# A change to a kernel

A Trainium2 kernel in Tile for eight cores. Each change is traced through the code before it is run; then its result is given, and at the end why.

## The inputs

From the reference program:

~~~python
D_MODEL = 2048
BATCH = 1
SEQ = 256
DEPTH = 1
HEAD_DIM = 64
N_NSA_HEADS = D_MODEL // (2 * HEAD_DIM)
N_NSA_KV = N_NSA_HEADS // 4
NSA_HPG = N_NSA_HEADS // N_NSA_KV
N_SB_HEADS = D_MODEL // (4 * HEAD_DIM)
N_FOX_HEADS = D_MODEL // (4 * HEAD_DIM)
MIX_WIDTH = (N_NSA_HEADS + N_SB_HEADS + N_FOX_HEADS) * HEAD_DIM
CMP_LEN = 32
CMP_STRIDE = 16
SLC_LEN = 64
SLC_TOPK = 8
WINDOW = 512
Q_BLOCK = 128
N_GROUPS = 4
EXPERTS_PER_GROUP = 4
N_EXPERTS = N_GROUPS * EXPERTS_PER_GROUP
INNER_TOPK = 2
D_FF_EXPERT = D_MODEL // 8
ALPHA = (2 * DEPTH) ** 0.25
BETA_INIT = (8 * DEPTH) ** -0.25
EPS = 1e-5
NEG_BIG = -1e30
SEL_BONUS = 1e6
NSA_Q_W = N_NSA_HEADS * HEAD_DIM
NSA_KV_W = N_NSA_KV * HEAD_DIM
SB_W = N_SB_HEADS * HEAD_DIM
FOX_W = N_FOX_HEADS * HEAD_DIM
PROJ_SIZES = (NSA_Q_W, NSA_KV_W, NSA_KV_W, NSA_KV_W, NSA_KV_W, NSA_KV_W, NSA_KV_W, 3 * N_NSA_HEADS, SB_W, SB_W, SB_W, FOX_W, FOX_W, FOX_W, N_FOX_HEADS)
V_PARTS = (2, 4, 6, 10, 13)
F32 = jnp.float32
~~~

The reference program's inputs, by name, type and shape, before any split over the cores:

~~~text
x: bfloat16 [1, 256, 2048]
w_in: bfloat16 [1, 2048, 5688]
cmp_pos_k: bfloat16 [1, 32, 64]
cmp_w1_k: bfloat16 [1, 32, 64, 64]
cmp_w2_k: bfloat16 [1, 64, 64]
cmp_pos_v: bfloat16 [1, 32, 64]
cmp_w1_v: bfloat16 [1, 32, 64, 64]
cmp_w2_v: bfloat16 [1, 64, 64]
fox_forget_bias: bfloat16 [1, 8]
norm_nsa: bfloat16 [1, 1024]
norm_sb: bfloat16 [1, 512]
norm_fox: bfloat16 [1, 512]
w_out: bfloat16 [1, 2048, 2048]
ln1_g: bfloat16 [1, 2048]
ln1_b: bfloat16 [1, 2048]
router_group_w: bfloat16 [1, 2048, 4]
router_group_b: bfloat16 [1, 4]
router_expert_w: bfloat16 [1, 2048, 16]
router_expert_b: bfloat16 [1, 16]
expert_w_gate: bfloat16 [1, 16, 2048, 256]
expert_w_up: bfloat16 [1, 16, 2048, 256]
expert_w_down: bfloat16 [1, 16, 256, 2048]
ln2_g: bfloat16 [1, 2048]
ln2_b: bfloat16 [1, 2048]
~~~

## The kernel

This version passes the check below. Parts that the changes do not touch are left out, as marked.

~~~python
import contextlib
import numpy as np
import ml_dtypes
from concourse import mybir, bass
BF = mybir.dt.bfloat16
F32 = mybir.dt.float32
ACT = mybir.ActivationFunctionType
ALU = mybir.AluOpType
AX = mybir.AxisListType
GROUP = [list(range(8))]
ALPHA = 2.0 ** 0.25
EPS = 1e-5
NEG = -1e30
CORES = ("core_a", "core_b", "hbm")
C_NQ, C_CK, C_CV, C_SK, C_SV, C_WK, C_WV, C_NG = 0, 1024, 1280, 1536, 1792, 2048, 2304, 2560
C_SBQ, C_SBK, C_SBV, C_FQ, C_FK, C_FV, C_FF = 2608, 3120, 3632, 4144, 4656, 5168, 5680
def input_shard_spec():
    return {
        "w_out": (None, None, CORES),
        "fox_forget_bias": (None, CORES),
        "norm_sb": (None, CORES),
        "norm_fox": (None, CORES),
        "expert_w_gate": (None, CORES, None, None),
        "expert_w_up": (None, CORES, None, None),
        "expert_w_down": (None, None, None, CORES),
    }
def _consts():
    p = np.arange(128)
    ident = np.eye(128)
# ... lines 30 to 42 left out
    iota1 = np.tile(np.arange(1, 129)[None, :], (128, 1))
# ... lines 44 to 59 left out
def kernel(tc, ins, outs):
# ... lines 61 to 66 left out
    V, S, T, G = nc.vector, nc.scalar, nc.tensor, nc.gpsimd
    D = nc.sync
# ... lines 69 to 71 left out
    pid = nc.sync.partition_id()
    grp = pid // 2
    par = pid % 2
    with contextlib.ExitStack() as st:
        pool = st.enter_context(tc.sbuf_pool(name="sb", bufs=1))
        pp = st.enter_context(tc.psum_pool(name="ps", bufs=2))
        st.enter_context(tc.manual_schedule(engines={mybir.EngineType.PE, mybir.EngineType.DVE, mybir.EngineType.Activation, mybir.EngineType.Pool}))
        def sb(shape, dt, name, tag=None):
            return pool.tile(shape, dt, name=name, tag=tag or name)
        def ps(shape, dt, tag):
            return pp.tile(shape, dt, name=tag, tag=tag)
# ... lines 83 to 85 left out
        D.dma_start(out=xs[:, :, 0:1024], in_=x_v[:, :, 0:1024])
        D.dma_start(out=cb[:, 0:128], in_=cb_d[:, 0:128])
        ident = cb[:, 0:128]
# ... lines 89 to 96 left out
        onesb = sb([128, 128], BF, "onesb")
        zb = sb([128, 512], BF, "zb")
        V.memset(zb[:], 0.0)
        def warm(n, N=256):
            wt = ps([128, 512], F32, "pp")
            for _ in range(n):
                T.matmul(wt[:, 0:N], zb[:, 0:128], zb[:, 0:N], start=True, stop=True)
        warm(18)
        validf = sb([128, 2], F32, "validf")
        epst = sb([128, 1], F32, "epst")
        hTv = sb([64, 4, 32], BF, "hTv")
        G.memset(hTv[:], 0.0)
# ... lines 109 to 115 left out
        G.memset(onesb[:], 1.0 / 1024)
        G.memset(epst[:], EPS)
        sgn = sb([2, 1], F32, "sgn")
        G.memset(sgn[:], 1.0)
        G.memset(sgn[0:1, :], -1.0)
        identf, f_one = cf[:, 0:128], cf[:, 128:256]
        b_nl = cb[:, 512:640]
        b_none = none_t[:]
        b_u1 = u1[:]
        def wdma(t_ap, cols, off):
            D.dma_start(out=t_ap, in_=w_in[:, :, bass.ds(off, cols)])
        w_q = sb([128, 16, 256], BF, "w_q", "wq")
        for half in range(2):
            if half:
                D.dma_start(out=xs[:, :, 1024:2048], in_=x_v[:, :, 1024:2048])
            D.dma_start(out=w_q[:, 8 * half:8 * half + 8], in_=w_in[:, 8 * half:8 * half + 8, bass.ds(C_NQ + grp * 256, 256)])
        D.dma_start(out=cb[:, 128:], in_=cb_d[:, 128:])
        G.tensor_copy(cf[:, 0:128], ident)
        G.tensor_copy(u1[:, 0:128], cb[:, 384:512])
        G.tensor_copy(validf[:], cb[:, 800:802])
        w_k = sb([128, 16, 64], BF, "w_k")
        wdma(w_k[:], 64, C_SK + par * 512 + grp * 64)
        qT = sb([67, 4, 256], BF, "qT")
        kT = sb([67, 256], BF, "kT")
        kcT = sb([67, 16], BF, "kcT")
        qF = sb([64, 256], BF, "qF")
        kF = sb([64, 256], BF, "kF")
        D.dma_start(out=qT[64:67].rearrange("p h t -> p (h t)"), in_=sl_d[bass.ds(pid, 1), :, :].rearrange("a r c -> (a r) c"))
        D.dma_start(out=kT[64:67, :], in_=aug_d[:, 0:256])
        D.dma_start(out=kcT[64:67, :], in_=aug_d[:, 256:272])
        def wload2(off0, off1, name, tag):
            t = sb([128, 16, 128], BF, name, tag)
            wdma(t[:, :, 0:64], 64, off0)
            wdma(t[:, :, 64:128], 64, off1)
            return t
        posr = sb([32, 2, 64], BF, "posr")
        for i, s in enumerate("kv"):
            D.dma_start(out=posr[:, i, :], in_=ins["cmp_pos_" + s][0])
        w_c = wload2(C_CK + grp * 64, C_CV + grp * 64, "w_c", "wt0")
        cw1 = sb([128, 2, 16, 64], BF, "cw1")
        cw2 = sb([64, 2, 64], BF, "cw2")
        for i, s in enumerate("kv"):
            for half in range(2):
                D.dma_start(out=cw1[half * 64:half * 64 + 64, i, :, :],
                            in_=ins["cmp_w1_" + s][0, half * 16:half * 16 + 16].rearrange("l d e -> d l e"))
            D.dma_start(out=cw2[:, i, :], in_=ins["cmp_w2_" + s][0])
        w_v1 = sb([128, 16, 80], BF, "w_v1")
        wdma(w_v1[:, :, 0:64], 64, C_SV + par * 512 + grp * 64)
        wdma(w_v1[:, :, 64:76], 12, C_NG + grp * 12)
        wdma(w_v1[:, :, 76:77], 1, C_FF + pid)
        fb = sb([128, 1], BF, "fb")
        D.dma_start(out=fb[:], in_=ins["fox_forget_bias"][0].partition_broadcast(128))
        own = sb([128, 34], F32, "own")
        D.dma_start(out=own[:], in_=own_d[bass.ds(pid, 1), :].rearrange("a c -> (a c)").partition_broadcast(128))
        ngr = sb([8, 128], BF, "ngr")
        D.dma_start(out=ngr[:], in_=ins["norm_nsa"][0].rearrange("(k p) -> k p", p=128))
        lgo = sb([2, 128], BF, "lgo")
        D.dma_start(out=lgo[:], in_=ins["ln1_g"][0, bass.ds(pid * 256, 256)].rearrange("(j p) -> j p", j=2))
        w_sb = wload2(C_SBQ + pid * 64, C_SBK + pid * 64, "w_sb", "wt1")
        w_f = wload2(C_FQ + pid * 64, C_FK + pid * 64, "w_f", "wt2")
        w_v2 = sb([128, 16, 128], BF, "w_v2", "wt3")
        wdma(w_v2[:, :, 0:64], 64, C_SBV + pid * 64)
        wdma(w_v2[:, :, 64:128], 64, C_FV + pid * 64)
        ngc = sb([128, 1], BF, "ngc")
        D.dma_start(out=ngc[0:64, :], in_=ins["norm_sb"][0].rearrange("(p o) -> p o", o=1))
        D.dma_start(out=ngc[64:128, :], in_=ins["norm_fox"][0].rearrange("(p o) -> p o", o=1))
        w_o = sb([128, 2, 8, 256], BF, "w_o")
        wo_d = ins["w_out"][0]
        D.dma_start(out=w_o[:, 0], in_=wo_d[0:1024].rearrange("(r p) c -> p r c", p=128))
        def gate_dma(t_ap, src_ap):
            G.tensor_copy(t_ap, src_ap)
        xT = sb([128, 16, 256], BF, "xT", "big1")
        def xtrans(kq):
            pt = ps([128, 4, 256], BF, "pt")
            for j in range(4):
                k = kq * 4 + j
                for tt in range(2):
                    T.transpose(pt[:, j, tt * 128:(tt + 1) * 128], xs[:, tt, k * 128:(k + 1) * 128], ident)
            V.tensor_copy(xT[:, kq * 4:kq * 4 + 2, :], pt[:, 0:2])
            S.copy(xT[:, kq * 4 + 2:kq * 4 + 4, :], pt[:, 2:4])
        xtrans(0)
        xtrans(1)
        warm(8)
        def projT(w, M=128, c0=0):
            acc = ps([128, 256], F32, "pp")
            for k in range(16):
                T.matmul(acc[0:M, :], w[:, k, c0:c0 + M], xT[:, k, :], start=(k == 0), stop=(k == 15))
            return acc
        def projN(w, c0, N, acc, tts=(0, 1)):
            for tt in tts:
                for k in range(16):
                    T.matmul(acc[:, tt, 0:N], xT[:, k, tt * 128:(tt + 1) * 128], w[:, k, c0:c0 + N], start=(k == 0), stop=(k == 15))
        def projK(w, acc, ks):
            for k in ks:
                T.matmul(acc[:], w[:, k, :], xT[:, k, :], start=(k == 0), stop=(k == 15))
        aq = [ps([128, 256], F32, "pp") for _ in range(2)]
# ... lines 212 to 218 left out
        for i in range(2):
            V.tensor_scalar(qT[0:64, 2 * i], aq[i][0:64], 0.125, None, op0=ALU.mult)
            S.mul(qT[0:64, 2 * i + 1], aq[i][64:128], 0.125)
        a = projT(w_k, 64)
        S.copy(kT[0:64], a[0:64])
        nm = sb([128, 2, 4], F32, "nm")
        rs = sb([128, 2, 4], F32, "rs")
        def score_mm(pr):
            sA = ps([128, 2, 256], F32, "sc")
            sB = ps([128, 2, 128], F32, "sc")
            for h in range(2):
                hh = 2 * pr + h
                T.matmul(sA[:, h, :], qT[:, hh, 128:256], kT[:, :], start=True, stop=False)
                T.matmul(sA[:, h, 128:256], ident, causal, start=False, stop=True)
            for h in range(2):
                hh = 2 * pr + h
                T.matmul(sB[:, h, :], qT[:, hh, 0:128], kT[:, 0:128], start=True, stop=False)
                T.matmul(sB[:, h, :], ident, causal, start=False, stop=True)
            return sA, sB
        def score_max(pr, sA, sB):
            V.reduce_max(nm[:, 1, 2 * pr:2 * pr + 2], sA[:], axis=AX.X, negate=True)
            V.reduce_max(nm[:, 0, 2 * pr:2 * pr + 2], sB[:], axis=AX.X, negate=True)
            return sb([128, 6, 128], BF, f"P{pr}")
        def exp_a(pr, P, sA):
            for h in range(2):
                hh = 2 * pr + h
                S.activation(P[:, 2 + 2 * h:4 + 2 * h, :].rearrange("p a b -> p (a b)"), sA[:, h, :], ACT.Exp, bias=nm[:, 1, hh:hh + 1], accum_out=rs[:, 1, hh:hh + 1])
        def exp_b(pr, P, sB):
            for h in range(2):
                hh = 2 * pr + h
                S.activation(P[:, h, :], sB[:, h, :], ACT.Exp, bias=nm[:, 0, hh:hh + 1], accum_out=rs[:, 0, hh:hh + 1])
        def ptrans(pr, P):
            ptp = ps([128, 6, 128], BF, "pt")
            for i in range(6):
                T.transpose(ptp[:, i, :], P[:, i, :], ident)
            return ptp, sb([128, 6, 128], BF, f"PT{pr}")
        posT = sb([128, 32], F32, "posT")
        pst = ps([128, 32], BF, "pt")
        T.transpose(pst[:], posr[:].rearrange("l i d -> l (i d)"), ident[0:32, 0:32])
        ac = ps([128, 256], F32, "pp")
# ... lines 259 to 276 left out
        pn = ps([128, 10], BF, "pt")
        T.transpose(pn[:, 0:8], ngr[:], ident[0:8, 0:8])
        T.transpose(pn[:, 8:10], lgo[:], ident[0:2, 0:2])
        ngn = sb([128, 8], F32, "ngn")
        gof = sb([128, 2], F32, "gof")
        hk = ps([128, 256], F32, "po")
# ... lines 283 to 302 left out
        a = ps([128, 2, 256], F32, "pp")
# ... lines 304 to 343 left out
        for tt in range(2):
            for h in range(4):
                o = sC[:, tt, h, 0:15]
                T.matmul(o, qT[:, h, tt * 128:(tt + 1) * 128], kcT[:, 0:15], start=True, stop=False)
                T.matmul(o, ident, cmask[:, tt * 16:tt * 16 + 15], start=False, stop=True)
        cm = sb([128, 2, 4], F32, "cm")
        cs = sb([128, 2, 4], F32, "cs")
        ce = sb([128, 2, 4, 15], F32, "ce")
        V.reduce_max(cm[:], sC[:, :, :, 0:15], axis=AX.X)
        V.tensor_tensor(ce[:], sC[:, :, :, 0:15], cm[:].unsqueeze(3).to_broadcast([128, 2, 4, 15]), op=ALU.subtract)
        S.activation(ce[:], ce[:], ACT.Exp)
        pv = ps([128, 2, 2, 2, 64], F32, "po")
        for pr in range(2):
            PT = PTs[pr]
# ... lines 358 to 362 left out
        on = sb([128, 2, 4, 64], F32, "on")
        for pr in range(2):
            hs = slice(2 * pr, 2 * pr + 2)
            V.tensor_tensor(on[:, :, hs], pv[:, pr], rs[:, :, hs].unsqueeze(3).to_broadcast([128, 2, 2, 64]), op=ALU.mult)
        V.tensor_copy(pc[:, :, :, 0:15], ce[:])
        V.reduce_sum(cs[:], ce[:], axis=AX.X)
        V.reciprocal(cs[:], cs[:])
        V.tensor_tensor(cs[:], cs[:], gtv[:, :, :, 0], op=ALU.mult)
        V.tensor_tensor(cs[:], cs[:], validf[:].unsqueeze(2).to_broadcast([128, 2, 4]), op=ALU.mult)
        sF = ps([128, 384], F32, "po")
        for i_ in range(2):
            nb = [nlh[:, i_, t_:t_ + 1].to_broadcast([128, 128]) for t_ in range(2)]
            T.matmul(sF[:, 128:384], nb[0], b_u1, start=(i_ == 0), stop=False)
            T.matmul(sF[:, 256:384], nb[1], b_u1[:, 0:128], start=False, stop=False)
            T.matmul(sF[:, 0:128], nb[0], b_u1[:, 0:128], start=False, stop=False)
        T.matmul(sF[:, 0:128], ident, causal, start=False, stop=False)
        T.matmul(sF[:, 256:384], ident, causal, start=False, stop=False)
        aS = ps([128, 256], F32, "pp")
        projK(w_sb, aS, range(0, 4))
        pcT = sb([128, 2, 128], BF, "pcT")
        ptc = ps([128, 2, 128], BF, "pt")
        for tt in range(2):
            T.transpose(ptc[:, tt, :], pc[:, tt].rearrange("p h n -> p (h n)"), ident)
        S.copy(pcT[:], ptc[:])
        projK(w_sb, aS, range(4, 10))
        poc = ps([128, 2, 4, 64], F32, "po")
        for tt in range(2):
            T.matmul(poc[:, tt].rearrange("p h d -> p (h d)"), pcT[:, tt, :], vc[:].rearrange("p h d -> p (h d)"), start=True, stop=True)
        projK(w_sb, aS, range(10, 16))
        obn = sb([128, 2, 256], BF, "obn")
        oc = sb([128, 2, 4, 64], F32, "oc")
        V.tensor_tensor(oc[:], poc[:], cs[:].unsqueeze(3).to_broadcast([128, 2, 4, 64]), op=ALU.mult)
        V.tensor_tensor(obn[:].rearrange("p t (h d) -> p t h d", h=4), oc[:], on[:], op=ALU.add)
        qS = sb([64, 256], BF, "qS")
        kS = sb([64, 256], BF, "kS")
        S.mul(qS[:], aS[0:64], 0.125)
        S.copy(kS[:], aS[64:128])
        aF = ps([128, 256], F32, "pp")
        projK(w_f, aF, range(0, 6))
        zA = ps([128, 384], F32, "sc")
        T.matmul(zA[:, 0:256], kS[:, 0:128], qS[:, :], start=True, stop=False)
        T.matmul(zA[:, 0:128], ident, strict_t, start=False, stop=True)
        T.matmul(zA[:, 256:384], kS[:, 128:256], qS[:, 128:256], start=True, stop=False)
        T.matmul(zA[:, 256:384], ident, strict_t, start=False, stop=True)
        sp = sb([128, 384], F32, "sp")
        sa = sb([128, 384], F32, "sa")
        S.activation(sa[:], zA[:], ACT.Abs)
        S.activation(sa[:], sa[:], ACT.Exp, scale=-1.0)
        S.activation(sa[:], sa[:], ACT.Ln, bias=1.0)
        mine1a = sb([128, 2, 256], BF, "mine1a")
        ev1a = sb([128, 8, 2, 256], BF, "ev1a", "big2")
# ... lines 414 to 417 left out
        AG = "R p f -> S p R f"
        wgu = [sb([128, 16, 512], BF, f"wgu{e}") for e in range(2)]
        def egate(e, i, q, gate):
            gate_dma(wgu[e][0:1, 8 * q, 256 * i:256 * i + 1], gate)
        def eload(e, i, q):
            src = ins[("expert_w_gate", "expert_w_up")[i]][0, e].rearrange("(k p) c -> p k c", p=128)
            D.dma_start(out=wgu[e][:, 8 * q:8 * q + 8, 256 * i:256 * i + 256], in_=src[:, 8 * q:8 * q + 8])
        with tc.collective(replica_groups=GROUP, shared_outs=[ev1a[:], ev1b[:]], sems=2) as cc:
            pot = ps([128, 2, 256], BF, "pt")
            for ch in range(2):
                for tt in range(2):
                    T.transpose(pot[:, ch, tt * 128:(tt + 1) * 128], obn[:, tt, ch * 128:(ch + 1) * 128], ident)
            V.tensor_copy(mine1a[:], pot[:])
            inc = cc.remote_dma_broadcast_einops(ev1a[:].rearrange("p r t c -> p r (t c)"), mine1a[:].rearrange("p t c -> p (t c)"), remote_sem=cc.sems[0], repeat=AG)
            cc.wait_inc(cc.sems[0], inc, acquire=[ev1a[:]])
            gate_dma(w_o[0:1, 1, 0, 0:1], mine1a[0:1, 0, 0:1])
            gate_dma(w_o[64:65, 1, 0, 0:1], mine1a[64:65, 0, 0:1])
            for k in range(5):
                V.tensor_scalar(w_o[:, 0, k], w_o[:, 0, k], ngn[:, k:k + 1], None, op0=ALU.mult)
            for k in range(5, 8):
                S.mul(w_o[:, 0, k], w_o[:, 0, k], ngn[:, k:k + 1])
            projK(w_f, aF, range(6, 16))
            V.scalar_tensor_tensor(sp[:], zA[:], 0.0, sa[:], op0=ALU.max, op1=ALU.add)
            sph = sb([128, 2, 384], BF, "sph")
            V.tensor_copy(sph[:, 0], sp[:])
            V.tensor_scalar(qF[:], aF[0:64, :], 0.125, None, op0=ALU.mult)
            S.copy(kF[:], aF[64:128, :])
            V.tensor_tensor(sph[:, 1], sp[:], sph[:, 0], op=ALU.subtract)
            zB = ps([128, 384], F32, "sc")
            T.matmul(zB[:, 0:256], kS[:, 0:128], qS[:, :], start=True, stop=False)
            T.matmul(zB[:, 256:384], kS[:, 128:256], qS[:, 128:256], start=False, stop=False)
            for c_ in (0, 256):
                T.matmul(zB[:, c_:c_ + 128], ident, strict_t, start=False, stop=False)
            av2 = ps([128, 2, 256], F32, "pp")
            v2 = sb([128, 2, 128], BF, "v2")
            projN(w_v2, 0, 128, av2, (0,))
            V.tensor_copy(v2[:, 0], av2[:, 0, 0:128])
            T.matmul(sF[:, 0:128], qF[:, 0:128], kF[:, 0:128], start=False, stop=False)
            T.matmul(sF[:, 128:384], qF[:, 128:256], kF[:, :], start=False, stop=True)
            for i_ in range(2):
                T.matmul(zB[:, 0:256], b_nl, sph[:, i_, 0:256], start=False, stop=False)
# ... lines 459 to 462 left out
            PF = sb([128, 3, 128], BF, "PF")
# ... lines 464 to 467 left out
            V.tensor_copy(ngf[:], ngc[:])
            S.activation(PF[:, 1:3, :].rearrange("p a b -> p (a b)"), sF[:, 128:384], ACT.Exp, bias=fm[:, 1:2], accum_out=fs[:, 1:2])
            S.activation(PF[:, 0, :], sF[:, 0:128], ACT.Exp, bias=fm[:, 0:1], accum_out=fs[:, 0:1])
            S.activation(aT[:], zB[:], ACT.Exp)
            xa = sb([128, 2, 256], F32, "xa")
            nsum = sb([128, 4, 512], BF, "nsum")
            nsq = sb([128, 4, 512], BF, "nsq")
            e1 = ev1a[:].rearrange("p (g b) t c -> p g b (t c)", b=2)
            for g_ in (2, 3):
                G.tensor_tensor(nsum[:, g_], e1[:, g_, 0], e1[:, g_, 1], op=ALU.add)
            V.tensor_tensor(nsum[:, 0:2], e1[:, 0:2, 0], e1[:, 0:2, 1], op=ALU.add)
            S.activation(nsq[:, 0:2], nsum[:, 0:2], ACT.Square)
            def v2b(ks):
                for k in ks:
                    T.matmul(av2[:, 1, 0:128], xT[:, k, 128:256], w_v2[:, k, :], start=(k == 0), stop=(k == 15))
            v2b(range(0, 10))
            ptf = ps([128, 3, 128], BF, "pt")
            for i in range(3):
                T.transpose(ptf[:, i, :], PF[:, i, :], ident)
            v2b(range(10, 16))
            PFT = sb([128, 3, 128], BF, "PFT")
            V.tensor_copy(PFT[:], ptf[:])
            V.reciprocal(fs[:], fs[:])
            V.tensor_copy(v2[:, 1], av2[:, 1, 0:128])
            pof = ps([128, 2, 64], F32, "po")
            pos_ = ps([128, 2, 64], F32, "po")
            T.matmul(pos_[:, 0, :], aT[:, 0:128], v2[:, 0, 0:64], start=True, stop=True)
            T.matmul(pos_[:, 1, :], aT[:, 128:256], v2[:, 0, 0:64], start=True, stop=False)
# ... lines 496 to 504 left out
            for sg_ in range(2):
                for tt in range(2):
                    S.activation(junk[:], ob[:, tt, 64 * sg_:64 * sg_ + 64], ACT.Square, scale=512.0 ** -0.5, accum_out=st1[:, tt * 2 + sg_:tt * 2 + sg_ + 1])
            warm(2)
            pob = ps([128, 256], BF, "pt")
            for tt in range(2):
                T.transpose(pob[:, tt * 128:(tt + 1) * 128], ob[:, tt, :], ident)
            V.tensor_scalar(mine1bb, pob[:], ngf[:], None, op0=ALU.mult)
            inc = cc.remote_dma_broadcast_einops(ev1b[:], mine1b[:], remote_sem=cc.sems[1], repeat=AG)
            cc.wait_inc(cc.sems[1], inc, acquire=[ev1b[:]])
# ... lines 515 to 517 left out
            egate(0, 1, 1, mine1bb[0:1, 0:1])
        D.dma_start(out=w_o[0:64, 1], in_=wo_d[1024:1536].rearrange("(r p) c -> p r c", p=64))
        xo = sb([128, 2, 256], BF, "xo")
        D.dma_start(out=xo[:], in_=x_v[:, :, bass.ds(pid * 256, 256)])
        D.dma_start(out=w_o[64:128, 1], in_=wo_d[1536:2048].rearrange("(r p) c -> p r c", p=64))
        gbr = sb([32, 128], BF, "gbr")
        gpk = sb([128, 2, 16], BF, "gpk")
# ... lines 525 to 530 left out
        eload(0, 0, 0)
        D.dma_start(out=rgw[:], in_=ins["router_group_w"][0].rearrange("(p k) c -> p k c", p=128))
        D.dma_start(out=rew[:], in_=ins["router_expert_w"][0].rearrange("(p k) c -> p k c", p=128))
        D.dma_start(out=gpk[:, 0, :], in_=ins["ln1_g"][0].rearrange("(p k) -> p k", p=128))
        D.dma_start(out=gpk[:, 1, :], in_=ins["ln1_b"][0].rearrange("(p k) -> p k", p=128))
        D.dma_start(out=ow[:, :, 0:4], in_=ins["router_group_w"][0, bass.ds(pid * 256, 256)].rearrange("(j p) c -> p j c", j=2))
        D.dma_start(out=ow[:, :, 4:20], in_=ins["router_expert_w"][0, bass.ds(pid * 256, 256)].rearrange("(j p) c -> p j c", j=2))
        D.dma_start(out=gbr[0:16, :], in_=ins["ln1_g"][0].rearrange("(k p) -> k p", p=128))
        D.dma_start(out=gbr[16:32, :], in_=ins["ln1_b"][0].rearrange("(k p) -> k p", p=128))
        D.dma_start(out=rb[:, 0:4], in_=ins["router_group_b"][0].partition_broadcast(128))
        D.dma_start(out=rb[:, 4:20], in_=ins["router_expert_b"][0].partition_broadcast(128))
        for i, nm_ in enumerate(("ln1_g", "ln1_b", "ln2_g")):
            D.dma_start(out=lno[:, i, :], in_=ins[nm_][0, bass.ds(pid * 256, 256)].partition_broadcast(128))
        gb2 = sb([2, 2048], BF, "gb2")
        D.dma_start(out=gb2[0:1, :], in_=ins["ln2_g"][0].unsqueeze(0))
        D.dma_start(out=gb2[1:2, :], in_=ins["ln2_b"][0].unsqueeze(0))
        for e, i, q in ((0, 0, 1), (0, 1, 0), (0, 1, 1)):
            eload(e, i, q)
        nsv = nsum[:].rearrange("p g (t c) -> p (g t) c", c=256)
        nqv = nsq[:].rearrange("p g (t c) -> p (g t) c", c=256)
        V.tensor_tensor(nsq[:, 2:4], nsum[:, 2:4], nsum[:, 2:4], op=ALU.mult)
        xoT = ps([128, 2, 256], BF, "pt")
        for j in range(2):
            for tt in range(2):
                T.transpose(xoT[:, j, tt * 128:(tt + 1) * 128], xo[:, tt, j * 128:(j + 1) * 128], ident)
        S.mul(xa[:], xoT[:], ALPHA)
        m0 = ps([128, 2, 256], F32, "pt")
        def m0mm(j):
            for k in range(8):
                T.matmul(m0[:, j, :], w_o[:, 0, k, j * 128:(j + 1) * 128], nsv[:, k, :], start=(k == 0), stop=(k == 7))
        m0mm(0)
        ssn = ps([128, 256], F32, "po")
        for k in range(8):
            T.matmul(ssn[:], onesb[:], nqv[:, k, :], start=(k == 0), stop=(k == 7))
        mine2 = [sb([128, 256], BF, f"mine2{t_}") for t_ in range(2)]
        ev2 = [sb([128, 8, 256], BF, f"ev2{t_}", ("cw1", "ev21")[t_]) for t_ in range(2)]
        mine3 = sb([128, 2, 26], F32, "mine3")
        ev3 = sb([128, 8, 52], F32, "ev3")
        ccol = sb([128, 2, 4, 2], F32, "ccol")
        crow = sb([2, 2, 512], BF, "crow")
        def wsums(e, pc_, groups):
            for g4 in groups:
                for k in range(16):
                    T.matmul(pc_[:, g4, :], wgu[e][:, k, g4 * 128:(g4 + 1) * 128], gbb[:, :, k], start=(k == 0), stop=(k == 15))
        def wrows(e, groups):
            pr_ = ps([2, 512], F32, "pt")
            for g4 in groups:
                T.transpose(pr_[:, g4 * 128:(g4 + 1) * 128], ccol[:, e, g4, :], identf)
            if len(groups) == 4:
                S.copy(crow[:, e, :], pr_[:])
            else:
                cv, pv_ = (t.rearrange("p (i f c) -> p i f c", i=2, f=2)[:, :, groups[0]] for t in (crow[:, e, :], pr_[:]))
                V.tensor_copy(cv, pv_)
        def bcast(dst, col):
            T.matmul(dst, col.to_broadcast([128, 128]), identf, start=True, stop=True)
        with tc.collective(replica_groups=GROUP, shared_outs=[ev2[0][:], ev2[1][:], ev3[:]], sems=3) as cc:
            rinv = sb([128, 4], F32, "rinv")
            V.reduce_sum(rinv[:], ev1b[:, :, 128:132].rearrange("p r s -> p s r"), axis=AX.X)
            S.activation(rinv[:], rinv[:], ACT.Ln, bias=epst[:])
            S.activation(rinv[:], rinv[:], ACT.Exp, scale=-0.5)
            rinn = sb([128, 256], F32, "rinn")
            S.activation(rinn[:], ssn[:], ACT.Ln, bias=epst[:])
            S.activation(rinn[:], rinn[:], ACT.Exp, scale=-0.5)
            rbc = ps([128, 256], F32, "po")
            for tt in range(2):
                for sg_ in range(2):
                    T.matmul(rbc[64 * sg_:64 * sg_ + 64, tt * 128:(tt + 1) * 128], rinv[:, tt * 2 + sg_:tt * 2 + sg_ + 1].to_broadcast([128, 64]), identf, start=True, stop=True)
            m0mm(1)
            rT = sb([128, 2, 256], F32, "rT")
            rTg = sb([128, 2, 256], F32, "rTg")
            for j in range(2):
                V.tensor_tensor(rT[:, j], m0[:, j], rinn[:], op=ALU.mult)
                V.tensor_tensor(rT[:, j], rT[:, j], xa[:, j], op=ALU.add)
                S.mul(rTg[:, j], rT[:, j], gof[:, j:j + 1])
            rB = sb([128, 256], BF, "rB")
            ev1s = sb([128, 8, 256], BF, "ev1s", "big0")
            V.tensor_copy(rB[:], rbc[:])
            for q in range(2):
                ks = slice(4 * q, 4 * q + 4)
                V.tensor_tensor(ev1s[:, ks, :], ev1[:, ks, 0:256], rB[:].unsqueeze(1).to_broadcast([128, 4, 256]), op=ALU.mult)
            gpf = sb([128, 2, 16], F32, "gpf")
            rwf = sb([128, 20, 16], F32, "rwf")
            grw = sb([128, 2, 20, 16], F32, "grw")
            grs = sb([128, 2, 20], F32, "grs")
            owf = sb([128, 2, 20], F32, "owf")
            lnf = sb([128, 3, 256], F32, "lnf")
            G.tensor_tensor(owf[:], ow[:], gof[:].unsqueeze(2).to_broadcast([128, 2, 20]), op=ALU.mult)
            G.tensor_copy(gpf[:], gpk[:])
            G.tensor_copy(rwf[:, 0:4], rgw[:].rearrange("p k c -> p c k"))
            G.tensor_copy(rwf[:, 4:20], rew[:].rearrange("p k c -> p c k"))
            for i in range(2):
                G.tensor_tensor(grw[:, i], rwf[:], gpf[:, i, :].unsqueeze(1).to_broadcast([128, 20, 16]), op=ALU.mult)
            for j in range(2):
                mj = ps([128, 256], F32, ("sc", "pp")[j])
                for k in range(8):
                    T.matmul(mj[:], w_o[:, 1, k, j * 128:(j + 1) * 128], ev1s[:, k, :], start=(k == 0), stop=(k == 7))
                V.scalar_tensor_tensor(mine2[j][:], mj[:], gof[:, j:j + 1], rTg[:, j], op0=ALU.mult, op1=ALU.add)
                V.tensor_tensor(rT[:, j], rT[:, j], mj[:], op=ALU.add)
                inc = cc.remote_dma_broadcast_einops(ev2[j][:], mine2[j][:], remote_sem=cc.sems[j], repeat=AG)
                cc.wait_inc(cc.sems[j], inc, acquire=[ev2[j][:]])
            pcs = ps([128, 4, 2], F32, "po")
            pgb = ps([128, 32], BF, "pt")
            T.transpose(pgb[:], gbr[:], ident[0:32, 0:32])
            gbb = sb([128, 2, 16], BF, "gbb")
            ptr = ps([128, 2, 256], F32, "pt")
            pl = ps([128, 2, 20], F32, "po")
            for j in range(2):
                for tt in range(2):
                    T.transpose(ptr[:, tt, j * 128:(j + 1) * 128], rT[:, j, tt * 128:(tt + 1) * 128], identf)
            for tt in range(2):
                for j in range(2):
                    T.matmul(pl[:, tt, :], rT[:, j, tt * 128:(tt + 1) * 128], owf[:, j, :], start=(j == 0), stop=(j == 1))
            V.tensor_copy(gbb[:].rearrange("p i k -> p (i k)"), pgb[:])
            wsums(0, pcs, (0, 1))
# ... lines 645 to 647 left out
            V.tensor_copy(mine3[:, :, 6:26], pl[:])
            S.copy(r[:], ptr[:])
            V.reduce_sum(grs[:], grw[:], axis=AX.X)
            inc = cc.remote_dma_broadcast_einops(ev3[:], mine3[:].rearrange("p t c -> p (t c)"), remote_sem=cc.sems[2], repeat=AG)
            cc.wait_inc(cc.sems[2], inc, acquire=[ev3[:]])
        wd_d = ins["expert_w_down"][0].rearrange("e (f p) c -> p e f c", p=128)
        wd = [sb([128, 4, 2, 256], BF, f"wd{q}", f"wt{q}") for q in range(4)]
        for i, q in ((0, 0), (0, 1), (1, 0), (1, 1)):
# ... lines 656 to 660 left out
        murow = sb([2, 256], BF, "murow")
# ... lines 662 to 664 left out
            acc.append([ps([128, 2, 256], F32, "pp"), ps([128, 2, 256], F32, "sc")])
        def gu(e, f, i, j, first):
            for r_ in range(8):
                c0 = i * 256 + f * 128
                T.matmul(acc[e][f][:, i, :], wgu[e][:, 2 * r_ + j, c0:c0 + 128], ev2[j][:, r_, :], start=(first and r_ == 0 and i == 0), stop=False)
        def corr(e, f):
            for i in range(2):
                c0 = i * 256 + f * 128
                T.matmul(acc[e][f][:, i, :], crow[:, e, c0:c0 + 128], murow[:], start=False, stop=(i == 1))
# ... lines 674 to 676 left out
                gb = ps([128, 40], F32, "po")
                T.matmul(gb[:], f_one, grs[:].rearrange("p i c -> p (i c)"), start=True, stop=True)
        wsums(0, pcs, (2, 3))
        GB = sb([128, 2, 20], F32, "GB")
        for i, f in G4[:2]:
            gu(0, f, i, 1, False)
        def gu1(f, i, pcf):
            for j in range(2):
                for r_ in range(8):
                    k = 2 * r_ + j
                    w_ = wgu[1][:, k, i * 256 + f * 128:i * 256 + f * 128 + 128]
                    fst = i == 0 and j == 0 and r_ == 0
                    T.matmul(acc[1][f][:, i, :], w_, ev2[j][:, r_, :], start=fst, stop=False)
                    T.matmul(pcf[:, i, :], w_, gbb[:, :, k], start=fst, stop=(i == 1 and j == 1 and r_ == 7))
# ... lines 691 to 705 left out
        ms = sb([128, 2, 2], F32, "ms")
# ... lines 707 to 710 left out
        V.tensor_copy(GB[:, 0, :], gb[:, 0:20])
        V.tensor_tensor(GB[:, 1, :], gb[:, 20:40], rb[:], op=ALU.add)
        for tt in range(2):
            V.scalar_tensor_tensor(lg[:, tt], lg[:, tt], rstd[:, tt:tt + 1], GB[:, 1, :], op0=ALU.mult, op1=ALU.add)
            V.scalar_tensor_tensor(lg[:, tt], GB[:, 0, :], nmr[:, tt:tt + 1], lg[:, tt], op0=ALU.mult, op1=ALU.add)
        gm = sb([128, 2], F32, "gm")
        oh = sb([128, 2, 4], F32, "oh")
        ge = sb([128, 2, 4], F32, "ge")
        gw = sb([128, 2], F32, "gw")
        V.reduce_max(gm[:], lg[:, :, 0:4], axis=AX.X)
        V.tensor_tensor(ge[:], lg[:, :, 0:4], gm[:].unsqueeze(2).to_broadcast([128, 2, 4]), op=ALU.subtract)
        V.tensor_scalar(oh[:], ge[:], 0.0, -1e30, op0=ALU.is_lt, op1=ALU.mult)
        S.activation(ge[:], ge[:], ACT.Exp)
        em = sb([128, 2, 4, 4], F32, "em")
        V.tensor_tensor(em[:], lg[:, :, 4:20].rearrange("p t (g e) -> p t g e", g=4), oh[:].unsqueeze(3).to_broadcast([128, 2, 4, 4]), op=ALU.add)
        m8 = sb([128, 2, 8], F32, "m8")
        emf = em[:].rearrange("p t g e -> p t (g e)")
        for tt in range(2):
            V.max(m8[:, tt, :], emf[:, tt])
        w2 = sb([128, 2, 2], F32, "w2")
        V.tensor_tensor(w2[:, :, 1], m8[:, :, 1], m8[:, :, 0], op=ALU.subtract)
        S.activation(w2[:, :, 1], w2[:, :, 1], ACT.Exp)
        S.preload_act_table_set("silu_and_others")
        S.copy(ccol[:, 0], pcs[:])
        wrows(0, range(4))
        for i, f in G4[2:]:
            gu(0, f, i, 1, False)
        ownv = own[:, 0:32].rearrange("p (a b) -> p a b", a=2)
        mk = sb([128, 2, 16], F32, "mk")
        V.tensor_tensor(mk[:], emf, m8[:, :, 1:2].to_broadcast([128, 2, 16]), op=ALU.is_ge)
        V.reduce_sum(gw[:], ge[:], axis=AX.X)
        V.tensor_scalar(w2[:, :, 0], w2[:, :, 1], 1.0, None, op0=ALU.add)
        V.tensor_tensor(gw[:], gw[:], w2[:, :, 0], op=ALU.mult)
        V.reciprocal(w2[:, :, 0], gw[:])
# ... lines 745 to 749 left out
        V.tensor_tensor(dw[:], w2[:, :, 0], w2[:, :, 1], op=ALU.subtract)
        for tt in range(2):
            V.tensor_scalar(eq[:, tt], emf[:, tt], m8[:, tt, 0:1], dw[:, tt:tt + 1], op0=ALU.is_equal, op1=ALU.mult)
            V.scalar_tensor_tensor(eq[:, tt], mk[:, tt], w2[:, tt, 1:2], eq[:, tt], op0=ALU.mult, op1=ALU.add)
        for e in range(2):
            V.tensor_tensor(gx[:, :, e, :], eq[:], ownv[:, e].unsqueeze(1).to_broadcast([128, 2, 16]), op=ALU.mult)
        V.reduce_sum(rows[:, :, 1:3], gx[:], axis=AX.X)
        V.tensor_tensor(rows[:, :, 1:3], rows[:, :, 1:3], rstd[:].unsqueeze(2).to_broadcast([128, 2, 2]), op=ALU.mult)
        V.tensor_copy(rows[:, :, 0], rstd[:])
        rowh = sb([128, 2, 2, 3], BF, "rowh")
        V.tensor_copy(rowh[:, 0], rows[:])
        V.tensor_tensor(rowh[:, 1], rows[:], rowh[:, 0], op=ALU.subtract)
        pms = ps([2, 256], F32, "pt")
        for tt in range(2):
            T.transpose(pms[:, tt * 128:(tt + 1) * 128], ms[:, tt, :], identf)
        V.tensor_copy(murow[:], pms[:])
        B3 = sb([128, 3, 256], F32, "B3")
        def brow(i):
            pB = ps([128, 256], F32, "pt")
            for tt in range(2):
                for h_ in range(2):
                    T.matmul(pB[:, tt * 128:(tt + 1) * 128], rowh[:, h_, tt, i:i + 1].to_broadcast([128, 128]), ident, start=(h_ == 0 and tt == 0), stop=(h_ == 1 and tt == 1))
            (V.tensor_copy if i % 2 else S.copy)(B3[:, i], pB[:])
        G.tensor_copy(lnf[:], lno[:])
        ho = sb([128, 2, 256], F32, "ho")
        for tt in range(2):
            G.tensor_scalar(ho[:, tt], r[:, tt], rstd[:, tt:tt + 1], nmr[:, tt:tt + 1], op0=ALU.mult, op1=ALU.add)
            G.tensor_tensor(ho[:, tt], ho[:, tt], lnf[:, 0], op=ALU.mult)
            G.tensor_tensor(ho[:, tt], ho[:, tt], lnf[:, 1], op=ALU.add)
        ev4t = [sb([128, 2, 8, 256], BF, f"ev4{e}", ("wq", "big2")[e]) for e in range(2)]
        ev4 = [[ev4t[e][:, f] for f in range(2)] for e in range(2)]
        py = [ps([128, 256], F32, "po") for _ in range(2)]
        def down(e, f, tt):
            for rr in range(8):
                T.matmul(py[tt][:], ev4[e][f][:, rr, tt * 128:(tt + 1) * 128], wd[rr // 2][:, (rr % 2) * 2 + e, f, :],
                         start=(e == 0 and f == 0 and rr == 0), stop=(e == 1 and f == 1 and rr == 7))
        with tc.collective(replica_groups=GROUP, shared_outs=[ev4t[0][:], ev4t[1][:]], sems=4) as cc:
            def finish_expert(e, f):
                A = acc[e][f]
                sg = sb([128, 256], F32, f"sg{e}{f}", f"sg{f}")
                su = sb([128, 256], F32, f"su{e}{f}", f"su{f}")
                hid = sb([128, 256], BF, f"hid{e}{f}", f"hid{f}")
                V.tensor_tensor(sg[:], A[:, 0], B3[:, 0], op=ALU.mult)
                S.activation(sg[:], sg[:], ACT.Silu)
                V.tensor_tensor(su[:], A[:, 1], B3[:, 1 + e], op=ALU.mult)
                V.tensor_tensor(hid[:], su[:], sg[:], op=ALU.mult)
                s_ = cc.sems[2 * e + f]
                inc = cc.remote_dma_broadcast_einops(ev4[e][f], hid[:], remote_sem=s_, repeat=AG)
                cc.wait_inc(s_, inc, acquire=[ev4[e][f]])
            brow(0)
            corr(0, 0)
            brow(1)
            corr(0, 1)
            finish_expert(0, 0)
            finish_expert(0, 1)
            brow(2)
            pcf = ps([128, 2, 2], F32, "pt")
            gu1(0, 0, pcf)
            gu1(0, 1, pcf)
            V.tensor_copy(ccol[:, 1, 0:3:2], pcf[:])
            pcf = ps([128, 2, 2], F32, "pt")
            gu1(1, 0, pcf)
            wrows(1, (0, 2))
            gu1(1, 1, pcf)
            corr(1, 0)
            finish_expert(1, 0)
            V.tensor_copy(ccol[:, 1, 1:4:2], pcf[:])
            down(0, 0, 0)
            wrows(1, (1, 3))
            down(0, 0, 1)
# ... lines 820 to 829 left out
        with tc.collective(replica_groups=GROUP, shared_outs=[ev5[0][:], ev5[1][:]], sems=2) as cc:
            def send5(tt):
                V.scalar_tensor_tensor(r2[:, tt], ho[:, tt], ALPHA, py[tt][:], op0=ALU.mult, op1=ALU.add)
                V.bn_stats(mine5[tt][:, 128:134], r2[:, tt])
                V.tensor_tensor(mine5[tt][:, 0:128].bitcast(BF), r2[:, tt], lnf[:, 2], op=ALU.mult)
                inc = cc.remote_dma_broadcast_einops(ev5[tt][:], mine5[tt][:], remote_sem=cc.sems[tt], repeat=AG)
                cc.wait_inc(cc.sems[tt], inc, acquire=[ev5[tt][:]])
# ... lines 837 to 848 left out
        def stats_a(tt):
            V.tensor_copy(g2[:, tt], ev5[tt][:, :, 128:134])
            V.bn_aggr(mv2[:, tt, :], g2[:, tt].rearrange("p r c -> p (r c)"))
            S.activation(lnv2[:, tt:tt + 1], mv2[:, tt, 1:2], ACT.Ln, bias=epst[:])
            S.activation(mv2[:, tt, 1:2], lnv2[:, tt:tt + 1], ACT.Exp, scale=0.5)
            S.activation(rstd2[:, tt:tt + 1], lnv2[:, tt:tt + 1], ACT.Exp, scale=-0.5)
        def stats_b(tt):
            T.transpose(pm2[:, tt], mv2[:, tt, :], identf)
            V.tensor_scalar(mrow2[:, tt], pm2[:, tt], sgn[:], None, op0=ALU.mult)
        def ident_part(tt, qs):
            u = ev5[tt][:].bitcast(BF)[:, :, 0:256]
            for q in qs:
                pf = ps([128, 512], F32, (("pp", "sc", "pt", "pp"), ("sc", "pt", "po", "pp"))[tt][q])
                T.matmul(pf[:], ident, u[:, 2 * q:2 * q + 2, :], start=True, stop=False)
                pfs[tt, q] = pf
        def row_part(tt):
            for q in range(4):
                T.matmul(pfs[tt, q][:], mrow2[:, tt], gb2[:, q * 512:q * 512 + 512], start=False, stop=True)
        def evac(tt, q):
            c = slice(q * 512, q * 512 + 512)
            if q % 2:
                V.tensor_scalar(y[tt][:, c], pfs[tt, q][:], rstd2[:, tt:tt + 1], None, op0=ALU.mult)
                D.dma_start(out=od[:, tt, c.start - 512:c.stop], in_=y[tt][:, c.start - 512:c.stop])
            else:
                S.mul(y[tt][:, c], pfs[tt, q][:], rstd2[:, tt:tt + 1])
        pm2 = ps([2, 2, 128], F32, "po")
        warm(8)
        ident_part(0, range(4))
        stats_a(0)
        stats_b(0)
        row_part(0)
        ident_part(1, range(3))
        evac(0, 0)
        stats_a(1)
        evac(0, 1)
        ident_part(1, (3,))
        stats_b(1)
        evac(0, 2)
        evac(0, 3)
        row_part(1)
        for q in range(4):
            evac(1, q)
~~~

## The check

Each version is built for the chip and then run in the instruction-level simulator with its race detector on. The run must end, and the outputs must be finite and agree with the reference within bounds. A version can fail by a data race, a semaphore race, a deadlock, NaN or inf, wrong values, a read of memory that it has not written, or a refusal by the build. The simulator fills memory that was never written with NaN and refuses most reads of bytes that still belong to an earlier tile. Tile gives a tile its slot at its first write; tiles of one tag take their slots in the order in which the code first writes them, while other ready work may be reordered; a deadlock over slots is found when the kernel is built.

## Change 1, to the kernel above

~~~diff
--- before.py
+++ after.py
@@ -143,6 +143,10 @@
         D.dma_start(out=qT[64:67].rearrange("p h t -> p (h t)"), in_=sl_d[bass.ds(pid, 1), :, :].rearrange("a r c -> (a r) c"))
         D.dma_start(out=kT[64:67, :], in_=aug_d[:, 0:256])
         D.dma_start(out=kcT[64:67, :], in_=aug_d[:, 256:272])
+        ngr = sb([8, 128], BF, "ngr")
+        D.dma_start(out=ngr[:], in_=ins["norm_nsa"][0].rearrange("(k p) -> k p", p=128))
+        lgo = sb([2, 128], BF, "lgo")
+        D.dma_start(out=lgo[:], in_=ins["ln1_g"][0, bass.ds(pid * 256, 256)].rearrange("(j p) -> j p", j=2))
         def wload2(off0, off1, name, tag):
             t = sb([128, 16, 128], BF, name, tag)
             wdma(t[:, :, 0:64], 64, off0)
@@ -167,10 +171,6 @@
         D.dma_start(out=fb[:], in_=ins["fox_forget_bias"][0].partition_broadcast(128))
         own = sb([128, 34], F32, "own")
         D.dma_start(out=own[:], in_=own_d[bass.ds(pid, 1), :].rearrange("a c -> (a c)").partition_broadcast(128))
-        ngr = sb([8, 128], BF, "ngr")
-        D.dma_start(out=ngr[:], in_=ins["norm_nsa"][0].rearrange("(k p) -> k p", p=128))
-        lgo = sb([2, 128], BF, "lgo")
-        D.dma_start(out=lgo[:], in_=ins["ln1_g"][0, bass.ds(pid * 256, 256)].rearrange("(j p) -> j p", j=2))
         w_sb = wload2(C_SBQ + pid * 64, C_SBK + pid * 64, "w_sb", "wt1")
         w_f = wload2(C_FQ + pid * 64, C_FK + pid * 64, "w_f", "wt2")
         w_v2 = sb([128, 16, 128], BF, "w_v2", "wt3")
@@ -397,6 +397,8 @@
         kS = sb([64, 256], BF, "kS")
         S.mul(qS[:], aS[0:64], 0.125)
         S.copy(kS[:], aS[64:128])
+        for k in (4, 5):
+            S.mul(w_o[:, 0, k], w_o[:, 0, k], ngn[:, k:k + 1])
         aF = ps([128, 256], F32, "pp")
         projK(w_f, aF, range(0, 6))
         zA = ps([128, 384], F32, "sc")
@@ -432,16 +434,16 @@
             cc.wait_inc(cc.sems[0], inc, acquire=[ev1a[:]])
             gate_dma(w_o[0:1, 1, 0, 0:1], mine1a[0:1, 0, 0:1])
             gate_dma(w_o[64:65, 1, 0, 0:1], mine1a[64:65, 0, 0:1])
-            for k in range(5):
+            for k in range(4):
                 V.tensor_scalar(w_o[:, 0, k], w_o[:, 0, k], ngn[:, k:k + 1], None, op0=ALU.mult)
-            for k in range(5, 8):
-                S.mul(w_o[:, 0, k], w_o[:, 0, k], ngn[:, k:k + 1])
             projK(w_f, aF, range(6, 16))
+            V.tensor_scalar(qF[:], aF[0:64, :], 0.125, None, op0=ALU.mult)
             V.scalar_tensor_tensor(sp[:], zA[:], 0.0, sa[:], op0=ALU.max, op1=ALU.add)
             sph = sb([128, 2, 384], BF, "sph")
             V.tensor_copy(sph[:, 0], sp[:])
-            V.tensor_scalar(qF[:], aF[0:64, :], 0.125, None, op0=ALU.mult)
             S.copy(kF[:], aF[64:128, :])
+            for k in (6, 7):
+                S.mul(w_o[:, 0, k], w_o[:, 0, k], ngn[:, k:k + 1])
             V.tensor_tensor(sph[:, 1], sp[:], sph[:, 0], op=ALU.subtract)
             zB = ps([128, 384], F32, "sc")
             T.matmul(zB[:, 0:256], kS[:, 0:128], qS[:, :], start=True, stop=False)
@@ -554,10 +556,10 @@
             for tt in range(2):
                 T.transpose(xoT[:, j, tt * 128:(tt + 1) * 128], xo[:, tt, j * 128:(j + 1) * 128], ident)
         S.mul(xa[:], xoT[:], ALPHA)
-        m0 = ps([128, 2, 256], F32, "pt")
+        m0 = [ps([128, 256], F32, "pt") for _ in range(2)]
         def m0mm(j):
             for k in range(8):
-                T.matmul(m0[:, j, :], w_o[:, 0, k, j * 128:(j + 1) * 128], nsv[:, k, :], start=(k == 0), stop=(k == 7))
+                T.matmul(m0[j][:], w_o[:, 0, k, j * 128:(j + 1) * 128], nsv[:, k, :], start=(k == 0), stop=(k == 7))
         m0mm(0)
         ssn = ps([128, 256], F32, "po")
         for k in range(8):
@@ -584,24 +586,24 @@
         def bcast(dst, col):
             T.matmul(dst, col.to_broadcast([128, 128]), identf, start=True, stop=True)
         with tc.collective(replica_groups=GROUP, shared_outs=[ev2[0][:], ev2[1][:], ev3[:]], sems=3) as cc:
+            m0mm(1)
             rinv = sb([128, 4], F32, "rinv")
             V.reduce_sum(rinv[:], ev1b[:, :, 128:132].rearrange("p r s -> p s r"), axis=AX.X)
-            S.activation(rinv[:], rinv[:], ACT.Ln, bias=epst[:])
-            S.activation(rinv[:], rinv[:], ACT.Exp, scale=-0.5)
             rinn = sb([128, 256], F32, "rinn")
             S.activation(rinn[:], ssn[:], ACT.Ln, bias=epst[:])
             S.activation(rinn[:], rinn[:], ACT.Exp, scale=-0.5)
+            S.activation(rinv[:], rinv[:], ACT.Ln, bias=epst[:])
+            S.activation(rinv[:], rinv[:], ACT.Exp, scale=-0.5)
+            rT = sb([128, 2, 256], F32, "rT")
+            rTg = sb([128, 2, 256], F32, "rTg")
+            for j in range(2):
+                V.tensor_tensor(rT[:, j], m0[j][:], rinn[:], op=ALU.mult)
+                V.tensor_tensor(rT[:, j], rT[:, j], xa[:, j], op=ALU.add)
+                S.mul(rTg[:, j], rT[:, j], gof[:, j:j + 1])
             rbc = ps([128, 256], F32, "po")
             for tt in range(2):
                 for sg_ in range(2):
                     T.matmul(rbc[64 * sg_:64 * sg_ + 64, tt * 128:(tt + 1) * 128], rinv[:, tt * 2 + sg_:tt * 2 + sg_ + 1].to_broadcast([128, 64]), identf, start=True, stop=True)
-            m0mm(1)
-            rT = sb([128, 2, 256], F32, "rT")
-            rTg = sb([128, 2, 256], F32, "rTg")
-            for j in range(2):
-                V.tensor_tensor(rT[:, j], m0[:, j], rinn[:], op=ALU.mult)
-                V.tensor_tensor(rT[:, j], rT[:, j], xa[:, j], op=ALU.add)
-                S.mul(rTg[:, j], rT[:, j], gof[:, j:j + 1])
             rB = sb([128, 256], BF, "rB")
             ev1s = sb([128, 8, 256], BF, "ev1s", "big0")
             V.tensor_copy(rB[:], rbc[:])
@@ -759,26 +761,21 @@
         rowh = sb([128, 2, 2, 3], BF, "rowh")
         V.tensor_copy(rowh[:, 0], rows[:])
         V.tensor_tensor(rowh[:, 1], rows[:], rowh[:, 0], op=ALU.subtract)
-        pms = ps([2, 256], F32, "pt")
-        for tt in range(2):
-            T.transpose(pms[:, tt * 128:(tt + 1) * 128], ms[:, tt, :], identf)
-        V.tensor_copy(murow[:], pms[:])
-        B3 = sb([128, 3, 256], F32, "B3")
-        def brow(i):
-            pB = ps([128, 256], F32, "pt")
-            for tt in range(2):
-                for h_ in range(2):
-                    T.matmul(pB[:, tt * 128:(tt + 1) * 128], rowh[:, h_, tt, i:i + 1].to_broadcast([128, 128]), ident, start=(h_ == 0 and tt == 0), stop=(h_ == 1 and tt == 1))
-            (V.tensor_copy if i % 2 else S.copy)(B3[:, i], pB[:])
         G.tensor_copy(lnf[:], lno[:])
         ho = sb([128, 2, 256], F32, "ho")
         for tt in range(2):
             G.tensor_scalar(ho[:, tt], r[:, tt], rstd[:, tt:tt + 1], nmr[:, tt:tt + 1], op0=ALU.mult, op1=ALU.add)
             G.tensor_tensor(ho[:, tt], ho[:, tt], lnf[:, 0], op=ALU.mult)
             G.tensor_tensor(ho[:, tt], ho[:, tt], lnf[:, 1], op=ALU.add)
+        B3 = sb([128, 3, 256], F32, "B3")
+        def brow(i):
+            pB = (t1[:, 256:512], t2[:, 0:256], t2[:, 256:512])[i]
+            for tt in range(2):
+                for h_ in range(2):
+                    T.matmul(pB[:, tt * 128:(tt + 1) * 128], rowh[:, h_, tt, i:i + 1].to_broadcast([128, 128]), ident, start=(h_ == 0 and tt == 0), stop=(h_ == 1 and tt == 1))
+            (V.tensor_copy if i % 2 else S.copy)(B3[:, i], pB)
         ev4t = [sb([128, 2, 8, 256], BF, f"ev4{e}", ("wq", "big2")[e]) for e in range(2)]
         ev4 = [[ev4t[e][:, f] for f in range(2)] for e in range(2)]
-        py = [ps([128, 256], F32, "po") for _ in range(2)]
         def down(e, f, tt):
             for rr in range(8):
                 T.matmul(py[tt][:], ev4[e][f][:, rr, tt * 128:(tt + 1) * 128], wd[rr // 2][:, (rr % 2) * 2 + e, f, :],
@@ -796,15 +793,22 @@
                 s_ = cc.sems[2 * e + f]
                 inc = cc.remote_dma_broadcast_einops(ev4[e][f], hid[:], remote_sem=s_, repeat=AG)
                 cc.wait_inc(s_, inc, acquire=[ev4[e][f]])
+            pcf = ps([128, 2, 2], F32, "pt")
+            gu1(0, 0, pcf)
+            t1 = ps([128, 512], F32, "pt")
+            t2 = ps([128, 512], F32, "po")
+            pms = t1[0:2, 0:256]
+            for tt in range(2):
+                T.transpose(pms[:, tt * 128:(tt + 1) * 128], ms[:, tt, :], identf)
+            V.tensor_copy(murow[:], pms)
             brow(0)
+            brow(1)
             corr(0, 0)
-            brow(1)
             corr(0, 1)
             finish_expert(0, 0)
             finish_expert(0, 1)
             brow(2)
-            pcf = ps([128, 2, 2], F32, "pt")
-            gu1(0, 0, pcf)
+            py = [ps([128, 256], F32, "po") for _ in range(2)]
             gu1(0, 1, pcf)
             V.tensor_copy(ccol[:, 1, 0:3:2], pcf[:])
             pcf = ps([128, 2, 2], F32, "pt")
@@ -872,10 +876,12 @@
             else:
                 S.mul(y[tt][:, c], pfs[tt, q][:], rstd2[:, tt:tt + 1])
         pm2 = ps([2, 2, 128], F32, "po")
-        warm(8)
+        warm(14)
         ident_part(0, range(4))
         stats_a(0)
+        warm(4)
         stats_b(0)
+        warm(2)
         row_part(0)
         ident_part(1, range(3))
         evac(0, 0)
~~~

### Trace

1. The hunks, in order.
 - H1/H2: the `ngr` and `lgo` tiles and loads move up, before `wload2`.
 - H3: `S.mul(w_o[:, 0, k], ...)` for k = 4, 5 is added after the `kS` copy.
 - H4: the DVE loop shrinks to `range(4)`, the ACT loop becomes k = 6, 7 after `kF`, and the `qF` write moves ahead of `sp`.
 - H5: `m0` becomes two tiles of tag "pt" instead of one.
 - H6: `m0mm(1)` moves to the top of the collective, Ln/Exp of `rinn` precede those of `rinv`, and the `rT` loop precedes `rbc`.
 - H7: `pms` and `brow` lose their own "pt" tiles; `py` leaves this place.
 - H8: `t1` ("pt") and `t2` ("po") carry `pms` and the three `brow` results; `gu1(0, 0, pcf)` moves to the front; `py` is created after `brow(2)`.
 - H9: `warm(8)` becomes `warm(14)`; `warm(4)` is added after `stats_a(0)` and `warm(2)` after `stats_b(0)`.

2. H1/H2. Both tiles have their own tags, and `T.transpose(pn[:, 0:8], ngr[:], ...)` still follows the loads. The `pid` register exists at the top. Nothing here loses its writer.

3. H3/H4: is every slice of `w_o[:, 0]` scaled exactly once? DVE takes 0, 1, 2, 3; ACT takes 4, 5 early and 6, 7 late. That makes eight slices, none twice, and all precede `m0mm(0)` in the text, so Tile adds the waits. The early ACT pair reads `ngn`, whose writer lies in left-out lines 283 to 302 or nearby; the tile is declared well before. The load `D.dma_start(out=w_o[:, 0], ...)` is far earlier. The gates write `w_o[0:1, 1, 0, 0:1]` and `w_o[64:65, 1, ...]`, the other half.

4. H4, `qF`: it reads `aF[0:64, :]`, and `projK(w_f, aF, range(6, 16))` with k = 15 closing the group is still ahead of it. `kF` reads the same bank from ACT; both accesses are in one tensor, where Tile orders two engines on one bank. Closed.

5. H5/H6, tag "pt", two slots. First writes run `pob`, `xoT`, `m0[0]`, `m0[1]`, `pgb`, `ptr`.
 - `m0[0]` takes the slot of `pob`, freed by `V.tensor_scalar(mine1bb, pob[:], ...)`.
 - `m0[1]` takes the slot of `xoT`, freed by `S.mul(xa[:], xoT[:], ALPHA)`.
 - `pgb` and `ptr` need the two `m0` tiles, freed by the two `V.tensor_tensor(rT[:, j], m0[j][:], rinn[:], ...)`.
 Those reads need `rinn`, which needs `ssn`, all issued on PE earlier than `pgb`. No cycle. The shape [128, 256] matches `rinn`.

6. H6, tag "po": `ssn` then `rbc`. `rbc` waits for `pos_` or `pof`, long evacuated, and its matmuls wait for `rinv` from ACT. ACT reaches `rinv` after `rinn`, then `rTg`; the latter needs `rT` on DVE, which needs `m0`, `rinn` and `xa`. The DVE read `rB` of `rbc` follows the `rT` loop. Every arrow points backwards in program order.

7. H7/H8, banks. `t1` is 512 fp32, 2 KiB, one bank.
 - `pms = t1[0:2, 0:256]` is written by two transposes, then read by DVE into `murow`.
 - `brow(0)` writes `t1[:, 256:512]`. Could its PE write collide with the DVE read of `pms`? Both are in one tensor, and Tile serializes same-bank accesses of two engines there.
 - The first `brow(0)` matmul has start (h_ = 0, tt = 0) and clears the bank's bits. With tt = 1, h_ = 0 there is no start, the bits of columns 384 to 511 are clear, so it overwrites; h_ = 1 adds. The Trainium skill's PSUM page gives that rule: a start clears bits over the bank, not data.
 - `t2`: `brow(1)` in columns 0 to 255 is copied out by DVE, then `brow(2)` uses 256 to 511. Its start clears the bits of columns that are no longer accumulated.

8. H8, slots. "pt": `pr_` of `wrows(0, ...)`, `pcf`, `t1`, second `pcf`, `pr_`, `pr_`. The second `pcf` takes the slot of `t1`, freed by the `murow` and `B3[:, 0]` copies. The next `pr_` takes that of the first `pcf`, freed by `V.tensor_copy(ccol[:, 1, 0:3:2], pcf[:])`, ahead of it. "po": `pcs`, `gb` are read before; `t2` takes one, `py[0]` the other, `py[1]` takes the slot of `t2` at `down(0, 0, 1)`, after `brow(2)` has been copied. `gu1(0, 0, pcf)` writes `acc[1][0]`, the other "pp" slot beside `acc[0][0]`. `down`, `brow` and `send5` see `py`, `t1`, `t2` as kernel locals bound before their first call. Some lines around `acc` are left out, but nothing printed closes a cycle.

9. H9: which slots does the tail use? `warm` does `wt = ps([128, 512], F32, "pp")` on each call, and `pp` is opened with `bufs=2`, so tag "pp" has two slots, A and B.
 - `warm(14)`: wt in A, say; nothing reads it, so it is free after its last matmul.
 - `ident_part(0, range(4))`: the tags are ("pp", "sc", "pt", "pp"). `pfs[0, 0]` takes B, `pfs[0, 3]` takes A.
 Both still have readers ahead: `row_part(0)` adds to each `pfs[0, q]`, and `evac(0, 0)` and `evac(0, 3)` read them.

10. Does anything free A or B before `warm(4)`? Between them stands only `stats_a(0)`, which touches `ev5`, `g2`, `mv2`, `lnv2`, `rstd2` and `epst`, no "pp" tile. So the first matmul of `warm(4)` needs a third "pp" tile and must wait for the release of `pfs[0, 0]`. That release waits for `S.mul(y[tt][:, c], pfs[tt, q][:], ...)` of `evac(0, 0)`, which reads after the matmul of `row_part(0)` into that tile. `row_part(0)` is a PE instruction after `warm(4)`.

11. Could PE run `row_part(0)` ahead of the warm matmuls? `tc.manual_schedule(engines={mybir.EngineType.PE, ...})` fixes PE order to that of the code. Besides, `row_part(0)` needs `mrow2` from `stats_b(0)`, whose transpose also stands behind `warm(4)`. The cycle is: wt of `warm(4)` needs `pfs[0, 0]` released, the release needs `evac(0, 0)`, that needs `row_part(0)`, and that needs PE past `warm(4)`. `warm(2)` before `row_part(0)` has the same shape.

12. Cross-check against the old tail: `ident_part(1, (3,))`, whose tag is "pp", is held back until after `evac(0, 0)`. That placement agrees with two "pp" slots both taken by tt = 0.

13. Weighing. H1 to H8 close on slot counts, bank order and slice coverage. H9 asks for a third live "pp" tile in a two-slot tag, on every schedule, with the release behind the request on the same in-order engine. The forecast is a deadlock over slots, found at build time.

Verdict before the run: it deadlocks (chance of passing: 3 in 100).

### Result

The version deadlocked.

~~~text
concourse.bass_interp.DeadlockException: Deadlock detected!
Tile pp_1495 (needed by I-1496, InstMatmult from kernel.py::103) is waiting for a slot of tag 'pp' (without tag= or offset=, a tile's tag is its name) of pool 'ps' (bufs=2); all of that tag's slots are held by pp_1482, pp_1488.
If the tiles on a line above must be live at the same time, raise bufs= for their tag or give some of them another tag.
Core 0, ins I-1497, InstMatmult from kernel.py::103 deadlocked waiting for instruction I-1496, InstMatmult from kernel.py::103 to start in instruction I-1497
Core 0, ins I-1498, InstMatmult from kernel.py::103 deadlocked waiting for instruction I-1497, InstMatmult from kernel.py::103 to start in instruction I-1498
Core 0, ins I-1500, InstMatmult from kernel.py::860 deadlocked waiting for instruction I-1499, InstMatmult from kernel.py::103 to start in instruction I-1500
Core 0, ins I-1501, InstTensorScalarPtr from kernel.py::861 deadlocked waiting for instruction I-1500, InstMatmult from kernel.py::860 to complete in instruction I-1501
Core 0, ins I-1503, InstMatmult from kernel.py::103 deadlocked waiting for instruction I-1500, InstMatmult from kernel.py::860 to start in instruction I-1503
Core 0, ins I-1505, InstMatmult from kernel.py::870 deadlocked waiting for instruction I-1501, InstTensorScalarPtr fr
~~~

## Trying a fix

Steps 10 and 11 found this fault. `pp_1495` is the tile of `warm(4)`; `pp_1482` and `pp_1488` are `pfs[0, 0]` and `pfs[0, 3]`. I-1500 is the transpose of `stats_b(0)`, I-1503 belongs to `warm(2)`. Both calls need a tag with a free slot, here "sc".

~~~diff
--- before.py
+++ after.py
@@ -98,6 +98,6 @@
         zb = sb([128, 512], BF, "zb")
         V.memset(zb[:], 0.0)
-        def warm(n, N=256):
-            wt = ps([128, 512], F32, "pp")
+        def warm(n, N=256, tag="pp"):
+            wt = ps([128, 512], F32, tag)
             for _ in range(n):
                 T.matmul(wt[:, 0:N], zb[:, 0:128], zb[:, 0:N], start=True, stop=True)
@@ -880,7 +880,7 @@
         ident_part(0, range(4))
         stats_a(0)
-        warm(4)
+        warm(4, tag="sc")
         stats_b(0)
-        warm(2)
+        warm(2, tag="sc")
         row_part(0)
         ident_part(1, range(3))
~~~

Of the two "sc" slots only `pfs[0, 1]` holds one there. Each warm tile has no reader, so its last matmul frees the other slot for the next warm tile and then for `pfs[1, 0]`, which already had to find it free before `evac(0, 1)`. No bank is added. The remaining risk is a value fault or a race in the earlier hunks, which the deadlock could have hidden; their printed order looks sound. Chance of passing: 90 in 100.

The patched version passed the check.

The run confirms that the patch closes the fault and that hunks H1 to H8 pass together with the longer fillers; none was tested alone, and the patched version was not run on a chip. It cures the fault and gives up no filler matmul. The forecast's "already had to find it free" is false: `evac(0, 1)` does not depend on `pfs[1, 0]`, which could have waited for it. The reader that frees the other "sc" slot is likely in left-out lines.

## Why change 1 failed

The rule that decides the case is that a tag has `bufs=2` live tiles, and a new tile's first write waits for the release of one of them; when that release needs later work on the same in-order engine, no order exists. The count comes from the code, and the message confirms it. Before the change only `warm(8)` stood there, ahead of `ident_part(0, ...)`, when no "pp" tile had readers still to come behind it.

On a chip. The build stops while the instructions are being ordered, so no program exists and nothing reaches a chip.

The trace in hindsight. Steps 9 to 11 decided it. Step 10 names only `pfs[0, 0]`; a release of `pfs[0, 3]` would serve too, but it also stands behind `row_part(0)`, so the conclusion holds. Step 13 is loose in placing "the release" on the same in-order engine: the reads that release the two tiles run on ACT (`evac(0, 0)`) and DVE (`evac(0, 3)`), and it is `row_part(0)`, which they need, that stands behind the request on PE.

Step 8 says more than the printed lines fix in "`py[0]` the other, `py[1]` takes the slot of `t2`": the two `py` tiles take both slots after `t2`, and which of them gets the slot of `t2` is not shown. Its conclusion stands either way, since `pcs`, `gb` and `t2` are all read without needing a `py` tile.

Step 3 rested on left-out lines for the writer of `ngn`, step 8 for those around `acc`. The patched version keeps H1 to H8, which settles those doubts for the checker.

To carry over. When the first write of a new tile is added while earlier tiles of its tag still have readers ahead, count the live tiles of that tag against `bufs`. If none is free, see whether each release that could serve needs, through any engine, work that can only come after the new write.
